# A change to a kernel

A Trainium2 kernel in raw Bass. Each change is traced through the code before it is run; then its result is given, and at the end why.

## The inputs

From the reference program:

~~~python
D_MODEL = 1024
BATCH = 1
SEQ = 1024
DEPTH = 1
SSM_HEADDIM = 64
SSM_HEADS = 16
SSM_INNER = SSM_HEADS * SSM_HEADDIM
SSM_GROUPS = 2
SSM_HPG = SSM_HEADS // SSM_GROUPS
SSM_STATE = 64
CONV_K = 4
CHUNK = 128
CONV_DIM = SSM_INNER + 2 * SSM_GROUPS * SSM_STATE
ATT_HEADS = 8
ATT_HEADDIM = 128
ATT_INNER = ATT_HEADS * ATT_HEADDIM
Q_BLOCK = 128
N_BRANCHES = 2
EPS = 1e-6
IN_SPLITS = (SSM_INNER, CONV_DIM, SSM_HEADS, ATT_INNER, ATT_INNER, ATT_INNER, ATT_INNER, ATT_HEADS, N_BRANCHES * D_MODEL)
IN_COLS = int(sum(IN_SPLITS))
CHUNK_2 = 64
D_MIX = D_MODEL
HEAD_DIM = 64
ATT_WIDTH = 3 * D_MIX // 8
ATT_HEADS_2 = ATT_WIDTH // HEAD_DIM
ATT_PAST_CHUNKS = 8
ATT_BAND = (ATT_PAST_CHUNKS + 1) * CHUNK_2
REL_CLIP = 128
ML_WIDTH = 3 * D_MIX // 8
ML_HEADS = ML_WIDTH // HEAD_DIM
CONV_WIDTH = 4
GLA_WIDTH = D_MIX - ATT_WIDTH - ML_WIDTH
GLA_HEADS = 4
GLA_DV = GLA_WIDTH // GLA_HEADS
GLA_DK = GLA_DV // 2
GLA_KW = GLA_HEADS * GLA_DK
GLA_RANK = 16
GLA_TAU = 16.0
def setup_inputs(seed=0):
    out = dict(first_inputs(seed))
    for name, value in second_inputs(seed + 1).items():
        if name != "x":
            out[name + "_2"] = value
    return out
def setup_inputs(seed=0):
    import zlib
    import numpy as np
    out = dict(_drawn_inputs(seed))
    spreads = {}
    factors = {'b_ada': 6.868,
     'norm_w': 3.819,
     'conv_b': 8.0,
     'd_skip': 129.427,
     'ssm_norm_w': 5.922,
     'b_gate': 21.34,
     'b_alpha_2': 4.986,
     'rel_bias_2': 8.0,
     'ml_norm_g_2': 3.247}
    for name, (base, spread) in spreads.items():
        noise = np.random.default_rng([zlib.crc32(name.encode()), seed]).standard_normal(out[name].shape)
        drawn = base * np.exp(spread * noise) if base else spread * noise
        out[name] = __import__('jax').numpy.asarray(drawn.astype(out[name].dtype))
    for name, factor in factors.items():
        out[name] = (out[name] * factor).astype(out[name].dtype)
    return out
~~~

## The kernel

This version passes the check below. Parts that the changes do not touch are left out, as marked.

~~~python
from contextlib import ExitStack
import concourse.bass as bass
from concourse import mybir
F32 = mybir.dt.float32
F32R = mybir.dt.float32r
ALU = mybir.AluOpType
ACT = mybir.ActivationFunctionType
AX = mybir.AxisListType
P = 128
T = 1024
D = 1024
KT = D // P
NT = T // P
HALF = 512
EPS = 1e-6
MASKED = -1e30
SSM_HEADS, SSM_P, SSM_N, SSM_G = 16, 64, 64, 2
# ... lines 18 to 20 left out
CONV_K = 4
XBC_TILES = (SSM_HEADS * SSM_P + 2 * SSM_G * SSM_N) // P
# ... lines 23 to 30 left out
PAIRS = 3
HD = 64
# ... lines 33 to 35 left out
ML_HEADS = 6
# ... lines 37 to 47 left out
BAND_TILES = 5
BANDW = BAND_TILES * P
REL = 128
VEC1 = {}
VEC2 = {}
def _count(table, sizes):
    at = 0
# ... lines 55 to 58 left out
NVEC1 = _count(VEC1, [("b_ada", 24), ("norm_w", 8), ("conv_w", CONV_K * XBC_TILES), ("conv_b", XBC_TILES),
                      ("ssm_norm_w", 8), ("b_gate", 16), ("final_norm_w", 8), ("c", 8)])
NVEC2 = _count(VEC2, [("norm_g_2", 8), ("conv_w_2", CONV_K * 2 * PAIRS), ("b_alpha_2", 1), ("final_g_2", 8),
                      ("ml_norm_g_2", PAIRS), ("gla_norm_g_2", 2)])
N_SMALL1 = 0
N_XBC = 1
# ... lines 65 to 78 left out
def build(nc, io, out):
    ctx = ExitStack()
    with ctx:
        def psum(name, shape):
            return ctx.enter_context(nc.psum_tensor(name, shape, F32))
        def sem(name):
            return ctx.enter_context(nc.semaphore(name))
        def scratch(name, shape):
            return nc.dram_tensor(name, shape, F32, kind="Internal").ap()
        base = (nc.sbuf_base + 63) // 64 * 64
        big = KT * T * 4
        at_ha, at_ya = base, base + 2 * big
# ... lines 91 to 93 left out
        at_arena = at_const + 5248
        arena_end = nc.sbuf_usable_end
        class Region:
            def __init__(self, at, end):
                self.at, self.end = at, end
            def __call__(self, name, shape, dt=F32):
                size = 4
                for s in shape[1:]:
                    size *= s
                t = nc.alloc_sbuf_tensor_at(name, shape, dt, offset=self.at)
                self.at += (size + 31) // 32 * 32
                assert self.at <= self.end, (name, self.at, self.end)
                return t
        def arena():
            return Region(at_arena, arena_end)
        def ya_region():
            return Region(at_ya, at_ya + 2 * big)
        ha = Region(at_ha, at_ya)
        ha_hi = ha("ha_hi", [P, KT, T], F32R)
        ha_lo = ha("ha_lo", [P, KT, T], F32R)
        ya = ya_region()
# ... lines 115 to 121 left out
        ident = cst("ident", [P, P])
        ones = cst("ones", [P, P])
        causal01 = cst("causal01", [P, P])
        vec1 = cst("vec1", [P, NVEC1])
        vec2 = cst("vec2", [P, NVEC2])
        ada = cst("ada", [P, 24])
        a1 = cst("a1", [P, 8])
        silu_c = cst("silu_c", [P, 8])
# ... lines 130 to 135 left out
        gate_bias2 = cst("gate_bias2", [64, 1])
# ... lines 137 to 143 left out
        acc = psum("acc", [P, 2, 2 * HALF])
        work = psum("work", [P, 4, HALF])
# ... lines 146 to 155 left out
        skew_scr = scratch("skew_scr", [P * 3 * P])
        bias_scr = scratch("bias_scr", [ML_HEADS, P, BANDW])
# ... lines 158 to 162 left out
        acc_free = [sem("acc_free0"), sem("acc_free1")]
        SPLITS = {0: 0, 3: KT, 5: 2 * KT, 7: 3 * KT, 8: 4 * KT, 13: 5 * KT}
        x_hi_done = sem("x_hi_done")
        LO_SPLITS = {0: 0, 7: KT, 13: 2 * KT}
        x_lo_done = sem("x_lo_done")
# ... lines 168 to 175 left out
        def wait_here(eng, s, value):
            eng.wait_ge(s, value)
            if eng not in ticks:
                ticks[eng] = sem(f"tick{len(ticks)}")
            eng.sem_inc(ticks[eng], 1)
        def load_w(sp, n, src, adv=0):
# ... lines 182 to 184 left out
        def split_hi(act, n, adv=0):
            act.wait_ge(w_loaded[n % 2], 16 * (n // 2 + 1) + 16 * adv)
            if n >= 2:
                act.wait_ge(mm_done, n - 1 + 2 * adv)
            act.activation(w_hi[:, n % 2, :, :], w_raw[:, n % 2, :, :], ACT.Copy).then_inc(hi_done, 1)
        def split_lo(dve, n, adv=0):
# ... lines 191 to 201 stand in the diff
                        mm = pe.matmul(acc[:, n % 2, h * HALF:(h + 1) * HALF], w[:, n % 2, k, :],
                                       x[:, k, h * HALF:(h + 1) * HALF],
                                       start=(k == 0 and i == 0), stop=(k == KT - 1 and i == 2))
            mm.then_inc(mm_done, 1)
        def project_part(pe, n, part, m, adv=0):
# ... lines 207 to 219 left out
        def read_half(act, n, half, m, dst, adv=0):
# ... lines 221 to 225 left out
            return act.activation(dst[:, s], acc[:, 0, s], ACT.Copy).then_inc(fill_free, 1)
        def projected(eng, n, adv=0):
            eng.wait_ge(mm_done, n + 1 + 2 * adv)
        def cols(w, off, width=P):
            return w.rearrange("(k p) c -> p k c", p=P)[:, :, bass.ds(off, width)]
        w_in, w_in2 = io["w_in"], io["w_in_2"]
        class Norm:
            squared = sem("norm_squared")
            summed = sem("norm_summed")
            rooted = sem("norm_rooted")
# ... lines 236 to 243 stand in the diff
                self.act_root(act, root)
            def act_root(self, act, root):
                act.wait_ge(self.summed, self.tiles + KT)
                act.activation(root[:, :], work[:, 0:2, :], ACT.Sqrt,
                               bias=eps_col[:, :], scale=1.0 / D).then_inc(self.rooted, 1)
            def pe(self, pe, sq_of):
                for f in range(KT):
                    pe.wait_ge(self.squared, self.tiles + f + 1)
# ... lines 252 to 255 left out
            def dve(self, dve, root, rstd):
                dve.wait_ge(self.rooted, self.use + 1)
                dve.reciprocal(rstd[:, :], root[:, :])
        class Softplus:
# ... lines 260 to 263 left out
            def act(self, act, u, e, relu):
                act.wait_ge(self.ready, self.use + 1)
                act.activation(e, u, ACT.Abs)
                act.activation(relu, u, ACT.Relu)
                act.drain()
                act.activation(e, e, ACT.Exp, scale=-1.0).then_inc(self.exped, 1)
# ... lines 270 to 279 left out
            def dve_series(self, dve, relu, s, s2, p):
                dve.tensor_scalar(p, s2, 1.0 / 15, None, ALU.mult)
                for c in (13, 11, 9, 7, 5, 3):
                    dve.drain()
                    dve.scalar_tensor_tensor(p, p, 1.0 / c, s2, ALU.add, ALU.mult)
                dve.drain()
                dve.scalar_tensor_tensor(p, p, 1.0, s, ALU.add, ALU.mult)
                dve.drain()
                dve.scalar_tensor_tensor(p, p, 2.0, relu, ALU.mult, ALU.add)
        ar = arena()
# ... lines 290 to 316 stand in the diff
                  ("ssm_norm_w", io["ssm_norm_w"]), ("b_gate", io["b_gate"]),
                  ("final_norm_w", io["final_norm_w"]), ("c", io["c"].rearrange("a d -> (a d)"))]
            v2 = [("norm_g_2", io["norm_g_2"].rearrange("a d -> (a d)")),
                  ("conv_w_2", io["conv_w_2"].rearrange("a j c -> (a j c)")),
                  ("b_alpha_2", io["b_alpha_2"].rearrange("a d -> (a d)")), ("final_g_2", io["final_g_2"]),
                  ("ml_norm_g_2", io["ml_norm_g_2"].rearrange("a d -> (a d)")),
                  ("gla_norm_g_2", io["gla_norm_g_2"].rearrange("a d -> (a d)"))]
            for rows, table, vs in ((rows1, VEC1, v1), (rows2, VEC2, v2)):
                for name, src in vs:
                    a, b = table[name]
                    yield rows[a:b, :], src.rearrange("(r p) -> r p", p=P)
        VECS = len(VEC1) + len(VEC2)
# ... lines 329 to 352 stand in the diff
            bg = io["b_gates_2"].rearrange("a (h b) -> (a h) b", b=1)
            act.dma_start(gate_bias2[0:ML_HEADS, :], bg[0:ML_HEADS, :]).then_inc(col_loaded, 16)
            act.dma_start(gate_bias2[32:32 + ML_HEADS, :], bg[ML_HEADS:2 * ML_HEADS, :]).then_inc(col_loaded, 16)
            act.dma_start(w_alpha[64:64 + GLA_RANK, :], io["w_alpha_2"].rearrange("a r k -> (a r) k")).then_inc(col_loaded, 16)
            for w in range(2):
# ... lines 358 to 396 stand in the diff
                    for f in range(4):
# ... lines 398 to 442 stand in the diff
            pool.memset(zero_col[:, :], 0.0)
            pool.memset(eps_col[:, :], EPS)
# ... lines 445 to 447 left out
            pool.affine_select(out=ident[:, :], in_=ident[:, :], compare_op=ALU.not_equal, fill=1.0,
                               base=0, pattern=[[-1, P]], channel_multiplier=1)
# ... lines 450 to 462 stand in the diff
        softplus1 = Softplus(0)
# ... lines 464 to 469 stand in the diff
                load_w(sp, N_XBC + 2, cols(w_in, XBC_OFF + 2 * P + 2 * P * j), adv=j)
# ... lines 471 to 486 stand in the diff
                    act.activation(row(xbc, 2 * j + b), conv_out[:, b, :], ACT.Silu,
                                   bias=dcol(vec1, VEC1, "conv_b", 2 * j + b)).then_inc(conv_silued, 1)
# ... lines 489 to 498 stand in the diff
            for j in range(1, CONV_K):
                dve.drain()
                last = dve.scalar_tensor_tensor(dst, src(j), tap(j), dst, ALU.mult, ALU.add)
# ... lines 502 to 518 stand in the diff
            for c in range(NCHUNK):
                t = slice(c * CHUNK, (c + 1) * CHUNK)
                dve.tensor_tensor_scan(acs[:, t], a[:, t], zero_col[0:SSM_HEADS, :].to_broadcast([SSM_HEADS, CHUNK]),
                                       0.0, ALU.add, ALU.add)
            f = slice(32, 32 + FOX_HEADS)
# ... lines 524 to 543 stand in the diff
            pool.wait_ge(sums_saved, 32)
            end_stage(pool, 1)
        ya = ya_region()
        x_st = ya("x_st", [P, 8, CHUNK])
        bc_st = ya("bc_st", [P, 2, CHUNK])
# ... lines 549 to 591 left out
        def pool_2(pool):
# ... lines 593 to 596 left out
            with pool.Fori(0, NCHUNK) as c:
# ... lines 598 to 614 left out
                pool.tensor_tensor(xskip[:, :, :], x_st[:, :, :],
                                   dskip[:, :].unsqueeze(2).to_broadcast([P, 8, CHUNK]), ALU.mult).then_inc(xskip_done, 1)
# ... lines 617 to 656 left out
        def act_2(act):
# ... lines 658 to 661 left out
            with act.Fori(0, NCHUNK) as c:
                split_hi(act, N_Z + 1, adv=c)
                act.wait_ge(turned2, c + 1)
                act.activation(tok16[:, :, :], work[:, 2, P:P + 32], ACT.Copy).then_inc(tok_ready, 1)
                act.activation(b_tok[:, :], work[:, 2, 0:P], ACT.Copy).then_inc(b_ready, 1)
# ... lines 667 to 679 left out
            for a in range(2):
                act.drain().then_inc(acc_free[a], NCHUNK)
            end_stage(act, 2)
        def dve_2(dve):
# ... lines 684 to 686 left out
            with dve.Fori(0, NCHUNK) as c:
# ... lines 688 to 702 left out
                dve.tensor_tensor(c_dec[:, :, :], e_acs[:, :, :],
                                  bc_st[:, 1, :].unsqueeze(1).to_broadcast([P, HPG, CHUNK]), ALU.mult).then_inc(cdec_done, 1)
# ... lines 705 to 793 left out
        ar = Region(at_arena + 8 * T * 4, arena_end)
        root4 = ar("root4", [P, T])
        rstd4 = ar("rstd4", [P, T])
        ar = arena()
# ... lines 798 to 817 left out
        def act_4(act):
            begin_stage(act, 4)
            norm4.act_root(act, root4)
            with act.Fori(0, 4) as j:
                for b in range(2):
                    split_hi(act, N_MIX1 + b + 1, adv=j)
                    act.wait_ge(g_loaded4[b], 16 * j + 16)
                    act.activation(gate4[:, b, :], gate4[:, b, :], ACT.Sigmoid,
                                   bias=dcol(vec1, VEC1, "b_gate", 2 * j + b)).then_inc(g_sigmoid, 1)
# ... lines 827 to 860 left out
        ar = arena()
# ... lines 862 to 1009 left out
        def dve_5(dve):
# ... lines 1011 to 1014 left out
            def head(h, ahead=True):
# ... lines 1016 to 1051 left out
                dve.wait_ge(x_hi_done, SPLITS[5] + h + 1)
# ... lines 1053 to 1057 left out
        ar = arena()
# ... lines 1059 to 1073 left out
        def act_6(act):
            begin_stage(act, 6)
            with act.Fori(0, 4) as j:
                for b in range(2):
                    split_hi(act, N_MIX2 + b + 1, adv=j)
                    act.wait_ge(g_loaded6[b], 16 * j + 16)
                    act.activation(gate6[:, b, :], gate6[:, b, :], ACT.Sigmoid,
                                   bias=vec1[:, VEC1["b_gate"][0] + 8:VEC1["b_gate"][1]][:, bass.ds(2 * j + b, 1)]
                                   ).then_inc(gate6_done, 1)
            end_stage(act, 6)
        def dve_6(dve):
            begin_stage(dve, 6)
            dve.drain().then_inc(gate6_used, 2)
            with dve.Fori(0, 4) as j:
                for b in range(2):
# ... lines 1089 to 1092 left out
                    dve.tensor_tensor(gate6[:, b, :], acc[:, n % 2, :], gate6[:, b, :], ALU.mult).then_inc(acc_free[n % 2], 1)
# ... lines 1094 to 1107 left out
        ar = Region(at_arena + big, arena_end)
# ... lines 1109 to 1114 left out
        def pe_7(pe):
            begin_stage(pe, 7)
            pe.wait_ge(x_lo_done, LO_SPLITS[7] + KT)
# ... lines 1118 to 1121 left out
        def act_7(act):
            begin_stage(act, 7)
            for k in range(KT):
                act.activation(ha_hi[:, k, :], merged[:, k, :], ACT.Copy).then_inc(x_hi_done, 1)
# ... lines 1126 to 1132 left out
        def dve_7(dve):
            begin_stage(dve, 7)
            dve.drain().then_inc(res_done, 2)
            for k in range(KT):
                dve.wait_ge(x_hi_done, SPLITS[7] + k + 1)
                dve.tensor_tensor(ha_lo[:, k, :], merged[:, k, :], ha_hi[:, k, :].bitcast(F32),
                                  ALU.subtract).then_inc(x_lo_done, 1)
            with dve.Fori(0, 4) as j:
                for b in range(2):
# ... lines 1142 to 1145 left out
                    dve.scalar_tensor_tensor(row(x1, 2 * j + b), acc[:, n % 2, :], ada[:, 16:24][:, bass.ds(2 * j + b, 1)],
                                             xt_tile[:, b, :], ALU.mult, ALU.add).then_inc(acc_free[n % 2], 1)
# ... lines 1148 to 1156 left out
        ar = arena()
# ... lines 1158 to 1180 left out
        def act_8(act):
            begin_stage(act, 8)
            norm8.act(act, x1, sq8, root8)
            for f in range(KT):
                act.wait_ge(x1_done, f + 1)
                if f >= 2:
                    act.wait_ge(norm9.summed, norm9.tiles + f - 1)
                act.activation(sq8[:, f % 2, :], x1[:, f, :], ACT.Square).then_inc(norm9.squared, 1)
            norm9.act_root(act, root9)
            for f in range(KT):
                act.wait_ge(v8_done, f + 1)
                act.activation(ha_hi[:, f, :], v8[:, f % 2, :], ACT.Copy).then_inc(x_hi_done, 1)
            end_stage(act, 8)
        def dve_8(dve):
# ... lines 1195 to 1202 left out
            for f in range(KT):
                dve.scalar_tensor_tensor(v8[:, f % 2, :], x1[:, f, :], vec2[:, VEC2["norm_g_2"][0] + f:][:, 0:1],
                                         rstd9[:, :], ALU.mult, ALU.mult).then_inc(v8_done, 1)
                dve.wait_ge(x_hi_done, SPLITS[8] + f + 1)
# ... lines 1207 to 1240 stand in the diff
        B_tok = keep("B_tok", [P, NT, 8])
        em_tok = keep("em_tok", [P, NT, 8])
        PAD = 3
        nxt = keep("nxt", [P, 4, T + 8])
        nxt_t = nxt[:, :, PAD:PAD + T]
        at_arena2 = keep.at
# ... lines 1247 to 1255 stand in the diff
        softplus_ml, softplus_al = Softplus(1), Softplus(2)
        gates_read, alpha_mul, m_ready, em_ready = sem("gates_read"), sem("alpha_mul"), sem("m_ready"), sem("em_ready")
        ab_ready, turned9 = sem("ab_ready"), sem("turned9")
# ... lines 1259 to 1263 left out
        def act_9(act):
            begin_stage(act, 9)
            def silu_gate(n, i):
                split_hi(act, n + 1)
                projected(act, n)
                act.activation(y2[:, i, :], acc[:, n % 2, :], ACT.Silu).then_inc(acc_free[n % 2], 1)
# ... lines 1270 to 1281 left out
            act.activation(em9[:, :], m9[:, :], ACT.Exp, scale=-1.0).then_inc(em_ready, 1)
            projected(act, N_GG)
            act.activation(y2[:, 6, :], acc[:, N_GG % 2, :], ACT.Silu).then_inc(acc_free[N_GG % 2], 1)
# ... lines 1285 to 1288 left out
            for i in range(4):
# ... lines 1290 to 1292 left out
                act.activation(nxt_t[:, i, :], acc[:, n % 2, :], ACT.Copy).then_inc(acc_free[n % 2], 1)
# ... lines 1294 to 1316 left out
        def dve_9(dve):
# ... lines 1318 to 1321 left out
            dve.tensor_scalar(spm["u"][:, :], acc[32:64, N_SMALL2 % 2, :], gate_bias2[32:64, :], -1.0, ALU.add,
                              ALU.mult).then_inc(acc_free[N_SMALL2 % 2], 1)
# ... lines 1324 to 1337 left out
            dve.tensor_tensor_scan(m9[:, :], lf[:, :], ig9[:, :], 0.0, ALU.add, ALU.max).then_inc(m_ready, 1)
# ... lines 1339 to 1351 left out
            for c in range(NCHUNK):
                dve.tensor_tensor_scan(b_gla[:, c, 1:1 + CHUNK], la[:, c * CHUNK:(c + 1) * CHUNK],
                                       zero_col[:, :].to_broadcast([P, CHUNK]), 0.0, ALU.add, ALU.add)
            for i in range(4):
                split_lo(dve, N_BAND + i + 1)
            end_stage(dve, 9)
        def pool_9(pool):
# ... lines 1359 to 1364 stand in the diff
            end_stage(pool, 9)
        ar = Region(at_arena2, arena_end)
# ... lines 1367 to 1372 left out
        ar = Region(at_ya, at_ya + big)
# ... lines 1374 to 1405 left out
        def pe_10(pe):
            begin_stage(pe, 10)
            with pe.Fori(0, PAIRS) as p:
                def fill(q):
                    project_part(pe, N_BAND + 4 + q // 4, q % 4, FILLS + 4 * p + q // 4, adv=2 * p)
                def scores(u):
                    m, r = divmod(u, 2)
                    k0 = m + 1 - band_tiles(u)
                    for c, a, b in band_chunks(u):
                        if c >= 2:
                            pe.wait_ge(logits_done, C5 + BC * p + c - 1)
                        pe.matmul(work[:, c % 2, 0:(b - a) * P], bq[r * HD:(r + 1) * HD, m * P:(m + 1) * P],
                                  bk[r * HD:(r + 1) * HD, (k0 + a) * P:(k0 + b) * P], start=True, stop=True).then_inc(qk_done, 1)
# ... lines 1419 to 1459 left out
        def act_10(act):
            begin_stage(act, 10)
            with act.Fori(0, PAIRS) as p:
# ... lines 1463 to 1472 left out
                act.activation(bv_tok[:, :, :], work[:, 2:4, :], ACT.Copy).then_inc(v_ready, 1)
                act.wait_ge(taken, V5 + p + 1)
                exps(0)
                for u in range(BU):
# ... lines 1477 to 1480 left out
                    for c, a, b in band_chunks(u):
                        act.wait_ge(p_turned, C5 + BC * p + c + 1)
                        act.activation(band_pt[:, u % 2, a:b, :], work[:, 2 + c % 2, 0:(b - a) * P], ACT.Copy).then_inc(p_copied, 1)
# ... lines 1484 to 1487 left out
        def dve_10(dve):
            begin_stage(dve, 10)
            dve.drain().then_inc(band_gated, 1)
            with dve.Fori(0, PAIRS) as p:
# ... lines 1492 to 1496 left out
                for u in range(BU):
# ... lines 1498 to 1500 left out
                    for c, a, b in band_chunks(u):
                        dve.wait_ge(qk_done, C5 + BC * p + c + 1)
                        dve.scalar_tensor_tensor(band_p[:, u % 2, a * P:b * P], work[:, c % 2, 0:(b - a) * P], HD_SCALE,
                                                 band_bias[:, u % 2, BANDW - w + a * P:BANDW - w + b * P],
                                                 ALU.mult, ALU.add).then_inc(logits_done, 1)
# ... lines 1506 to 1513 left out
                dve.tensor_tensor(att_tok[:, :, :], acc[:, 1, :].rearrange("p (u d) -> p u d", d=HD),
                                  band_inv[:, :].unsqueeze(2).to_broadcast([P, BU, HD]), ALU.mult).then_inc(tok_done, 1)
# ... lines 1516 to 1519 left out
        ar = Region(at_arena2, arena_end)
# ... lines 1521 to 1528 left out
        ar = Region(at_ya, at_ya + big)
# ... lines 1530 to 1535 left out
        ar = Region(at_arena2 + 20 * T + 512, arena_end)
# ... lines 1537 to 1545 left out
        def pt_row(jb):
            at = jb * NT - jb * (jb - 1) // 2
# ... lines 1548 to 1715 left out
        ar = Region(at_arena2, arena_end)
# ... lines 1717 to 1780 left out
        def pe_12(pe):
            begin_stage(pe, 12)
            pe.wait_ge(nxt_ready, NXT_READY)
            for c in range(NCHUNK):
                for i in range(2):
                    at = c * 2 + i
# ... lines 1787 to 1982 left out
        ar = Region(at_arena, arena_end)
# ... lines 1984 to 2119 left out
def kernel(**inputs):
# ... lines 2121 to 2126 left out
    io = {name: nc.dram_tensor(f"in_{name}", a.shape, F32, kind="ExternalInput").ap() for name, a in arrays.items()}
# ... lines 2128 to 2131 left out
~~~

## The check

Each version is built for the chip and then run in the instruction-level simulator with its race detector on. The run must end, and the outputs must be finite and agree with the reference within bounds. A version can fail by a data race, a semaphore race, a deadlock, NaN or inf, wrong values, a read of memory that it has not written, or a refusal by the build. The simulator fills memory that was never written with NaN and refuses most reads of bytes that still belong to an earlier tile. The race detector takes semaphore waits and drains, with what follows from them, as order. Queue order serves between TensorE's matmuls and transposes, except in the row-tile case below; on another engine it does not order a compute instruction's write after an earlier compute instruction's read, whatever the distance. It also counts as data races, when nothing orders them, two engines on one PSUM bank and 32-partition quadrant, reads included; two matmuls from different row tiles of one tiling mode into one bank and quadrant; and two Pool instructions in which different Q7 cores both read or both write the same 16 partitions, the cores being counted from each operand's start partition. A wait on an engine's compute instruction covers its earlier compute instructions. Most reads of SBUF or PSUM bytes last written under another tensor's name are refused, padding included.

## Change 1, to the kernel above

~~~diff
--- before.py
+++ after.py
@@ -191,11 +191,13 @@
             dve.wait_ge(hi_done, n + 1 + 2 * adv)
             dve.tensor_tensor(w_lo[:, n % 2, :, :], w_raw[:, n % 2, :, :],
                               w_hi[:, n % 2, :, :].bitcast(F32), ALU.subtract).then_inc(lo_done, 1)
-        def project(pe, n, x_hi, x_lo, adv=0):
+        def project(pe, n, x_hi, x_lo, adv=0, after=None):
             pe.wait_ge(lo_done, n + 1 + 2 * adv)
             if n >= 2:
                 pe.wait_ge(acc_free[n % 2], n // 2 + adv)
             for k in range(KT):
+                if after is not None:
+                    pe.wait_ge(x_lo_done, after + k + 1)
                 passes = [(w_hi, x_hi), (w_hi, x_lo), (w_lo, x_hi)]
                 for i, (w, x) in enumerate(passes):
                     for h in range(2):
@@ -236,8 +238,9 @@
             def __init__(self, use):
                 self.use = use
                 self.tiles = use * KT
-            def act(self, act, x, sq, root):
+            def act(self, act, x, sq, root, beside=lambda f: None):
                 for f in range(KT):
+                    beside(f)
                     if f >= 2:
                         act.wait_ge(self.summed, self.tiles + f - 1)
                     act.activation(sq[:, f % 2, :], x[:, f, :], ACT.Square).then_inc(self.squared, 1)
@@ -290,27 +293,28 @@
         x_tok = ar("x_tok", [P, NT, D])
         sq0 = ar("sq0", [P, 2, T])
         rstd0 = ar("rstd0", [P, T])
-        v0 = ar("v0", [P, 1, T])
-        root0 = Region(at_arena, arena_end)("root0", [P, T])
-        v0b = Region(at_arena + 4096, arena_end)("v0b", [P, 2, T])
+        rows1 = ar("rows1", [P, P])
+        rows2 = ar("rows2", [P, P])
+        xn = arena()("xn", [P, KT, T])
+        root0 = Region(at_arena + big, arena_end)("root0", [P, T])
+        h_tile = Region(at_arena + big, arena_end)("h_tile", [P, 2, T])
         xt = Region(at_ya, at_ya + big)("xt", [P, KT, T])
-        w_ada = Region(at_ha, at_ha + 3 * big + big)("w_ada_lo", [P, 5, 3 * D])
-        w_ada_b = Region(at_ya + big, at_ya + 2 * big)("w_ada_hi", [P, 2, 3 * D])
-        w_ada_c = Region(at_arena, arena_end)("w_ada_last", [P, 1, 3 * D])
-        rows1 = Region(at_ya + big + 24576, at_ya + 2 * big)("rows1", [P, P])
-        rows2 = Region(at_ya + big + 25088, at_ya + 2 * big)("rows2", [P, P])
-        x_loaded = [sem(f"x_loaded{i}") for i in range(4)]
-        vec_loaded, col_loaded, ada_loaded = sem("vec_loaded"), sem("col_loaded"), sem("ada_loaded")
-        ada_last = sem("ada_last")
+        w_ada = Region(at_ha, at_ya)("w_ada", [P, KT, 2 * D])
+        w_ada_g = Region(at_ya + big, at_ya + 2 * big)("w_ada_g", [P, KT, D])
+        shift_sum, scale_sum, gate_sum = w_ada[:, 0, 0:D], w_ada[:, 0, D:2 * D], w_ada_g[:, 0, :]
+        pair_loaded = [sem(f"pair_loaded{i}") for i in range(4)]
+        vec_loaded, col_loaded = sem("vec_loaded"), sem("col_loaded")
         consts = sem("consts")
-        zeroed = sem("zeroed")
         vec_turned, vec_ready = sem("vec_turned"), sem("vec_ready")
         xt_turned = sem("xt_turned")
         xt_act, xt_dve = sem("xt_act"), sem("xt_dve")
         silu_c_done, ada_mul = sem("silu_c_done"), sem("ada_mul")
+        slice_scaled = sem("slice_scaled")
+        pool_steps = sem("pool_steps")
+        dve_steps = sem("dve_steps")
+        XN_DVE = 5
         xt_saved = sem("xt_saved")
         norm0 = Norm(0)
-        v0_scaled, v0_shifted = sem("v0_scaled"), sem("v0_shifted")
         def vec_sources():
             v1 = [("b_ada", io["b_ada"]), ("norm_w", io["norm_w"]),
                   ("conv_w", io["conv_w"].rearrange("j c -> (j c)")), ("conv_b", io["conv_b"]),
@@ -329,24 +333,27 @@
         def sp_0(sp):
             x = io["x"].rearrange("a (t p) d -> p (a t) d", p=P)
             for i in range(NT):
-                sp.dma_start(x_tok[:, i, :], x[:, i, :]).then_inc(x_loaded[i // 2], 16)
+                sp.dma_start(x_tok[:, i, :], x[:, i, :]).then_inc(pair_loaded[i // 2], 16)
+            sp.wait_ge(vec_loaded, 16 * VECS)
             wa = io["w_ada"].rearrange("(k p) c -> p k c", p=P)
-            for k in range(5):
-                sp.dma_start(w_ada[:, k, :], wa[:, k, :]).then_inc(ada_loaded, 16)
-            for k in range(2):
-                sp.dma_start(w_ada_b[:, k, :], wa[:, 5 + k, :]).then_inc(ada_loaded, 16)
-            sp.wait_ge(xt_turned, 2 * NT)
-            sp.dma_start(w_ada_c[:, 0, :], wa[:, 7, :]).then_inc(ada_last, 16)
+            for k in range(KT):
+                if k % 2 == 0:
+                    sp.wait_ge(pair_loaded[k // 2], 32)
+                sp.dma_start(w_ada[:, k, :], wa[:, k, 0:2 * D]).then_inc(pair_loaded[k // 2], 16)
             sp.dma_start(w_raw[:, 0, :, 0:32], cols(w_in, DT_OFF, 32)).then_inc(w_loaded[0], 16)
             sp.dma_start(w_raw[:, 0, :, 32:P], cols(w_in, F_OFF, P - 32)).then_inc(w_part, 16)
             load_w(sp, N_XBC, cols(w_in, XBC_OFF))
+            for k in range(KT):
+                if k % 2 == 0:
+                    sp.wait_ge(pair_loaded[k // 2], 64)
+                sp.dma_start(w_ada_g[:, k, :], wa[:, k, 2 * D:3 * D]).then_inc(pair_loaded[k // 2], 16)
             sp.wait_ge(xt_act, NT)
             sp.wait_ge(xt_dve, NT)
             sp.dma_start(xt_scr, xt[:, :, :]).then_inc(xt_saved, 16)
         def act_0(act):
             for dst, src in vec_sources():
                 act.dma_start(dst, src).then_inc(vec_loaded, 16)
-            act.wait_ge(zeroed, 1)
+            act.wait_ge(consts, 1)
             act.dma_start(sp_bias[0:SSM_HEADS, :], io["dt_bias"].rearrange("(h a) -> h a", a=1)).then_inc(col_loaded, 16)
             act.dma_start(sp_bias[32:32 + FOX_HEADS, :], io["b_f"].rearrange("(h a) -> h a", a=1)).then_inc(col_loaded, 16)
             act.dma_start(neg_a[:, :], io["a_log"].rearrange("(h a) -> h a", a=1)).then_inc(col_loaded, 16)
@@ -358,39 +365,53 @@
                 ds = io["d_skip"].rearrange("(t w) -> w t", w=2)[w, :]
                 act.dma_start(dskip[64 * w:64 * w + 64, :], ds.partition_broadcast(64),
                               allow_slow_non_contiguous=True).then_inc(col_loaded, 16)
+            def copy_xt(i):
+                act.wait_ge(xt_turned, 2 * i + 1)
+                act.activation(xt[:, 0:4, i * P:(i + 1) * P], acc[:, i % 2, 0:HALF], ACT.Copy).then_inc(xt_act, 1)
+            for i in range(NT // 2):
+                copy_xt(i)
             act.wait_ge(vec_turned, 1)
             act.activation(vec1[:, :], work[:, 0, 0:NVEC1], ACT.Copy)
             act.activation(vec2[:, :], work[:, 1, 0:NVEC2], ACT.Copy).then_inc(vec_ready, 1)
             act.drain()
             act.activation(silu_c[:, :], vec1[:, VEC1["c"][0]:VEC1["c"][1]], ACT.Silu).then_inc(silu_c_done, 1)
+            for i in range(NT // 2, NT):
+                copy_xt(i)
+            act.drain()
+            act.wait_ge(xt_dve, NT)
+            def scale_slice(k, w, count):
+                act.wait_ge(pair_loaded[k // 2], count)
+                act.activation(w[:, k, 0:D], w[:, k, 0:D], ACT.Copy, scale=silu_c[:, k:k + 1]).then_inc(slice_scaled, 1)
+            norm0.act(act, xt, sq0, root0, beside=lambda f: f >= 2 and scale_slice(f - 2, w_ada, 64))
+            for k in range(KT - 2, KT):
+                scale_slice(k, w_ada, 64)
             act.wait_ge(col_loaded, 16 * 8)
             act.activation(neg_a[:, :], neg_a[:, :], ACT.Exp)
             act.drain()
             act.activation(neg_a[:, :], neg_a[:, :], ACT.Copy, scale=-1.0)
-            for i in range(NT):
-                act.wait_ge(xt_turned, 2 * i + 1)
-                act.activation(xt[:, 0:4, i * P:(i + 1) * P], acc[:, i % 2, 0:HALF], ACT.Copy).then_inc(xt_act, 1)
-            act.drain()
-            act.wait_ge(xt_dve, NT)
-            norm0.act(act, xt, sq0, root0)
             act.wait_ge(w_part, 16)
-            split_hi(act, 0)
+            split_hi(act, N_SMALL1)
+            for k in range(KT // 2):
+                scale_slice(k, w_ada_g, 96)
+            act.wait_ge(dve_steps, 3)
             for f in range(KT):
-                act.wait_ge(v0_scaled, f + 1)
-                if f >= 2:
-                    act.wait_ge(x_lo_done, f - 1)
-                act.activation(v0b[:, f % 2, :], v0[:, 0, :], ACT.Identity, bias=ada[:, f:f + 1]).then_inc(v0_shifted, 1)
-                act.drain()
-                act.activation(ha_hi[:, f, :], v0b[:, f % 2, :], ACT.Copy).then_inc(x_hi_done, 1)
+                if f == XN_DVE:
+                    act.wait_ge(pool_steps, 2)
+                act.activation(ha_hi[:, f, :], xn[:, f, :], ACT.Identity, scale=a1[:, f:f + 1],
+                               bias=ada[:, f:f + 1]).then_inc(x_hi_done, 1)
+            split_hi(act, N_XBC)
+            for k in range(KT // 2, KT):
+                scale_slice(k, w_ada_g, 96)
             end_stage(act, 0)
         def pe_0(pe):
             pe.wait_ge(consts, 1)
-            pe.wait_ge(vec_loaded, 16 * VECS)
-            pe.transpose(work[:, 0, 0:NVEC1], rows1[0:NVEC1, :], ident[0:NVEC1, 0:NVEC1])
-            pe.transpose(work[:, 1, 0:NVEC2], rows2[0:NVEC2, :], ident[0:NVEC2, 0:NVEC2]).then_inc(vec_turned, 1)
             for i in range(NT):
+                if i == NT // 2:
+                    pe.wait_ge(vec_loaded, 16 * VECS)
+                    pe.transpose(work[:, 0, 0:NVEC1], rows1[0:NVEC1, :], ident[0:NVEC1, 0:NVEC1])
+                    pe.transpose(work[:, 1, 0:NVEC2], rows2[0:NVEC2, :], ident[0:NVEC2, 0:NVEC2]).then_inc(vec_turned, 1)
                 if i % 2 == 0:
-                    pe.wait_ge(x_loaded[i // 2], 32)
+                    pe.wait_ge(pair_loaded[i // 2], 32)
                 for g in range(2):
                     if i >= 2:
                         pe.wait_ge(xt_dve if g else xt_act, i - 1)
@@ -398,45 +419,60 @@
                         mm = pe.transpose(acc[:, i % 2, g * HALF + f * P:g * HALF + (f + 1) * P],
                                           x_tok[:, i, (4 * g + f) * P:(4 * g + f + 1) * P], ident[:, :])
                     mm.then_inc(xt_turned, 1)
-            pe.wait_ge(ada_loaded, 16 * 7)
-            pe.wait_ge(ada_last, 16)
-            pe.wait_ge(silu_c_done, 1)
-            for m in range(24):
-                for k in range(KT):
-                    w = w_ada[:, k, :] if k < 5 else w_ada_b[:, k - 5, :] if k < 7 else w_ada_c[:, 0, :]
-                    mm = pe.matmul(work[:, 2, m:m + 1], w[:, m * P:(m + 1) * P], silu_c[:, k:k + 1],
-                                   start=(k == 0), stop=(k == KT - 1))
-            mm.then_inc(ada_mul, 1)
             pe.wait_ge(vec_ready, 1)
             norm0.pe(pe, lambda f: sq0[:, f % 2, :])
+            pe.wait_ge(pool_steps, 1)
+            sum_columns(pe, shift_sum, 0)
+            pe.wait_ge(dve_steps, 1)
+            sum_columns(pe, scale_sum, KT).then_inc(ada_mul, 1)
+            project(pe, N_SMALL1, ha_hi, ha_lo, after=LO_SPLITS[0])
             end_stage(pe, 0)
+        def sum_columns(pe, x, m0):
+            for m in range(KT):
+                mm = pe.matmul(work[:, 2, m0 + m:m0 + m + 1], x[:, m * P:(m + 1) * P], ones[:, 0:1], start=True, stop=True)
+            return mm
         def dve_0(dve):
             for i in range(NT):
                 dve.wait_ge(xt_turned, 2 * i + 2)
                 dve.tensor_copy(xt[:, 4:8, i * P:(i + 1) * P],
                                 acc[:, i % 2, HALF:2 * HALF].rearrange("p (f t) -> p f t", f=4)).then_inc(xt_dve, 1)
+            dve.wait_ge(silu_c_done, 1)
+            for k in range(KT):
+                if k % 2 == 0:
+                    dve.wait_ge(pair_loaded[k // 2], 64)
+                w, c = w_ada[:, k, D:2 * D], silu_c[:, k:k + 1]
+                if k == 0:
+                    dve.tensor_scalar(scale_sum, w, c, None, ALU.mult)
+                else:
+                    dve.drain()
+                    e = dve.scalar_tensor_tensor(scale_sum, w, c, scale_sum, ALU.mult, ALU.add)
+            e.then_inc(dve_steps, 1)
+            norm0.dve(dve, root0, rstd0)
+            dve.drain().then_inc(dve_steps, 1)
+            dve.wait_ge(xt_act, NT)
+            for f in range(XN_DVE):
+                dve.tensor_tensor(xn[:, f, :], xt[:, f, :], rstd0[:, :], ALU.mult)
+            split_lo(dve, N_SMALL1)
             dve.wait_ge(ada_mul, 1)
             dve.wait_ge(vec_ready, 1)
-            dve.tensor_tensor(ada[:, :], work[:, 2, 0:24], vec1[:, VEC1["b_ada"][0]:VEC1["b_ada"][1]], ALU.add)
+            dve.tensor_tensor(ada[:, 0:16], work[:, 2, 0:16], vec1[:, VEC1["b_ada"][0]:VEC1["b_ada"][0] + 16], ALU.add)
             dve.drain()
             dve.scalar_tensor_tensor(a1[:, :], ada[:, 8:16], 1.0, vec1[:, VEC1["norm_w"][0]:VEC1["norm_w"][1]],
                                      ALU.add, ALU.mult)
-            norm0.dve(dve, root0, rstd0)
-            dve.drain()
-            dve.wait_ge(xt_act, NT)
-            split_lo(dve, 0)
+            dve.drain().then_inc(dve_steps, 1)
             for f in range(KT):
-                if f >= 1:
-                    dve.wait_ge(v0_shifted, f)
-                dve.scalar_tensor_tensor(v0[:, 0, :], xt[:, f, :], a1[:, f:f + 1], rstd0[:, :],
-                                         ALU.mult, ALU.mult).then_inc(v0_scaled, 1)
-                dve.wait_ge(x_hi_done, f + 1)
-                dve.tensor_tensor(ha_lo[:, f, :], v0b[:, f % 2, :], ha_hi[:, f, :].bitcast(F32),
+                if f == XN_DVE:
+                    dve.wait_ge(pool_steps, 2)
+                dve.tensor_scalar(h_tile[:, f % 2, :], xn[:, f, :], a1[:, f:f + 1], ada[:, f:f + 1], ALU.mult, ALU.add)
+                dve.wait_ge(x_hi_done, SPLITS[0] + f + 1)
+                dve.drain()
+                dve.tensor_tensor(ha_lo[:, f, :], h_tile[:, f % 2, :], ha_hi[:, f, :].bitcast(F32),
                                   ALU.subtract).then_inc(x_lo_done, 1)
+            split_lo(dve, N_XBC)
             end_stage(dve, 0)
         def pool_0(pool):
             pool.memset(sp_bias[:, :], 0.0)
-            pool.memset(gate_bias2[:, :], 0.0).then_inc(zeroed, 1)
+            pool.memset(gate_bias2[:, :], 0.0)
             pool.memset(ident[:, :], 0.0)
             pool.memset(ones[:, :], 1.0)
             pool.memset(causal01[:, :], 1.0)
@@ -450,13 +486,27 @@
             pool.affine_select(out=causal01[:, :], in_=causal01[:, :], compare_op=ALU.is_ge, fill=0.0,
                                base=0, pattern=[[1, P]], channel_multiplier=-1)
             pool.drain().then_inc(consts, 1)
+            sum_slices(pool, shift_sum, w_ada, 0)
+            pool.drain().then_inc(pool_steps, 1)
+            pool.wait_ge(xt_act, NT)
+            pool.wait_ge(xt_dve, NT)
+            pool.wait_ge(dve_steps, 2)
+            for f in range(XN_DVE, KT):
+                pool.tensor_tensor(xn[:, f, :], xt[:, f, :], rstd0[:, :], ALU.mult)
+            pool.drain().then_inc(pool_steps, 1)
             end_stage(pool, 0)
+        def sum_slices(pool, total, w, before):
+            for k in range(1, KT):
+                pool.wait_ge(slice_scaled, before + k + 1)
+                pool.drain()
+                pool.tensor_tensor(total, total, w[:, k, 0:D], ALU.add)
         ar = arena()
         xbc = ar("xbc", [P, XBC_TILES, T])
         spt = ar("spt", [64, T])
         acs = ar("acs", [SSM_HEADS, T])
-        ya = ya_region()
+        ya = Region(at_ya + big + T * 4, at_ya + 2 * big)
         sp1 = {k: ya(f"sp1_{k}", [64, T]) for k in ("u", "e", "relu", "s", "s2", "p")}
+        ya = Region(at_ya, at_ya + big)
         conv_in = ya("conv_in", [P, 2, T + 8])
         conv_out = ya("conv_out", [P, 2, T])
         fcum = ya("fcum", [64, T])
@@ -464,6 +514,7 @@
         pad_zeroed = sem("pad_zeroed")
         conved, conv_silued = sem("conved"), sem("conv_silued")
         sums_ready, sums_saved = sem("sums_ready"), sem("sums_saved")
+        series = ya("series", [64, KT])
         def sp_1(sp):
             with sp.Fori(0, XBC_TILES // 2 - 1) as j:
                 load_w(sp, N_XBC + 1, cols(w_in, XBC_OFF + P + 2 * P * j), adv=j)
@@ -471,16 +522,14 @@
             load_w(sp, N_Z - 1, cols(w_in, XBC_OFF + (XBC_TILES - 1) * P))
         def act_1(act):
             begin_stage(act, 1)
-            act.wait_ge(xt_saved, 16)
             act.drain().then_inc(conv_silued, 2)
-            split_hi(act, N_XBC)
             softplus1.act(act, sp1["u"][:, :], sp1["e"][:, :], sp1["relu"][:, :])
+            act.wait_ge(pad_zeroed, 1)
             with act.Fori(0, XBC_TILES // 2) as j:
                 for b in range(2):
                     n = N_XBC + b
                     split_hi(act, n + 1, adv=j)
                     projected(act, n, adv=j)
-                    act.wait_ge(pad_zeroed, 1)
                     act.wait_ge(conved, 2 * j + b + 1)
                     act.activation(conv_in[:, b, 3:3 + T], acc[:, n % 2, :], ACT.Copy).then_inc(acc_free[n % 2], 1)
                     act.wait_ge(conved, 2 * j + b + 3)
@@ -489,10 +538,11 @@
             end_stage(act, 1)
         def pe_1(pe):
             begin_stage(pe, 1)
-            project(pe, N_SMALL1, ha_hi, ha_lo)
             with pe.Fori(0, XBC_TILES // 2) as j:
                 for b in range(2):
                     project(pe, N_XBC + b, ha_hi, ha_lo, adv=j)
+            pe.wait_ge(pool_steps, 3)
+            sum_columns(pe, gate_sum, 2 * KT).then_inc(ada_mul, 1)
             end_stage(pe, 1)
         def conv_taps(dve, dst, src, tap):
             dve.tensor_scalar(dst, src(0), tap(0), None, ALU.mult)
@@ -502,17 +552,26 @@
             return last
         def dve_1(dve):
             begin_stage(dve, 1)
-            dve.wait_ge(xt_saved, 16)
             dve.drain().then_inc(conved, 2)
-            split_lo(dve, N_XBC)
             projected(dve, N_SMALL1)
             dve.wait_ge(col_loaded, 16 * 8)
             dve.tensor_scalar(sp1["u"][:, :], acc[0:64, 0, :], sp_bias[:, :], sp_sign[:, :], ALU.add,
                               ALU.mult).then_inc(acc_free[0], 1)
             dve.drain().then_inc(softplus1.ready, 1)
             softplus1.dve_ratio(dve, *(sp1[k][:, :] for k in ("e", "s", "s2")))
-            softplus1.dve_series(dve, *(sp1[k][:, :] for k in ("relu", "s", "s2")), spt[:, :])
-            dve.drain()
+            dve.drain().then_inc(dve_steps, 1)
+            def tiles(j):
+                for b in range(2):
+                    n = N_XBC + b
+                    split_lo(dve, n + 1, adv=j)
+                    dve.wait_ge(acc_free[n % 2], n // 2 + 1 + j)
+                    dve.wait_ge(conv_silued, 2 * j + b + 1)
+                    conv_taps(dve, conv_out[:, b, :], lambda k: conv_in[:, b, k:k + T],
+                              lambda k: vec1[:, VEC1["conv_w"][0] + k * XBC_TILES:][:, bass.ds(2 * j + b, 1)]
+                              ).then_inc(conved, 1)
+            with dve.Fori(0, 3) as j:
+                tiles(j)
+            dve.wait_ge(pool_steps, 4)
             a = sp1["u"][0:SSM_HEADS, :]
             dve.tensor_scalar(a, spt[0:SSM_HEADS, :], neg_a[:, :], None, ALU.mult)
             dve.drain()
@@ -524,20 +583,33 @@
             dve.tensor_tensor_scan(fcum[f, :], spt[f, :], zero_col[f, :].to_broadcast([FOX_HEADS, T]),
                                    0.0, ALU.add, ALU.add)
             dve.drain().then_inc(sums_ready, 1)
-            with dve.Fori(0, XBC_TILES // 2) as j:
-                for b in range(2):
-                    n = N_XBC + b
-                    split_lo(dve, n + 1, adv=j)
-                    dve.wait_ge(acc_free[n % 2], n // 2 + 1 + j)
-                    dve.wait_ge(conv_silued, 2 * j + b + 1)
-                    conv_taps(dve, conv_out[:, b, :], lambda k: conv_in[:, b, k:k + T],
-                              lambda k: vec1[:, VEC1["conv_w"][0] + k * XBC_TILES:][:, bass.ds(2 * j + b, 1)]
-                              ).then_inc(conved, 1)
+            with dve.Fori(3, XBC_TILES // 2) as j:
+                tiles(j)
+            dve.wait_ge(ada_mul, 2)
+            dve.tensor_tensor(ada[:, 16:24], work[:, 2, 16:24], vec1[:, VEC1["b_ada"][0] + 16:VEC1["b_ada"][1]], ALU.add)
             end_stage(dve, 1)
         def pool_1(pool):
             begin_stage(pool, 1)
             pool.wait_ge(xt_saved, 16)
             pool.memset(conv_in[:, :, 0:3], 0.0).then_inc(pad_zeroed, 1)
+            for i in range(KT):
+                pool.memset(series[:, i:i + 1], 1.0 / (2 * i + 1))
+            sum_slices(pool, gate_sum, w_ada_g, KT)
+            pool.drain().then_inc(pool_steps, 1)
+            pool.wait_ge(dve_steps, 4)
+            relu, s, s2, p = (sp1[k][:, :] for k in ("relu", "s", "s2", "p"))
+            term = [series[:, i:i + 1].to_broadcast([64, T]) for i in range(KT)]
+            pool.tensor_tensor(p, s2, term[KT - 1], ALU.mult)
+            for i in range(KT - 2, -1, -1):
+                pool.drain()
+                pool.tensor_tensor(p, p, term[i], ALU.add)
+                pool.drain()
+                pool.tensor_tensor(p, p, s2 if i else s, ALU.mult)
+            pool.drain()
+            pool.tensor_tensor(p, p, p, ALU.add)
+            pool.drain()
+            pool.tensor_tensor(spt[:, :], p, relu, ALU.add)
+            pool.drain().then_inc(pool_steps, 1)
             pool.wait_ge(sums_ready, 1)
             pool.dma_start(acs_scr, acs[:, :]).then_inc(sums_saved, 16)
             pool.dma_start(fcum_scr, fcum[32:32 + FOX_HEADS, :]).then_inc(sums_saved, 16)
@@ -1207,34 +1279,8 @@
                 dve.tensor_tensor(ha_lo[:, f, :], v8[:, f % 2, :], ha_hi[:, f, :].bitcast(F32), ALU.subtract)
                 dve.drain()
             end_stage(dve, 8)
-        ar = Region(v8_end := ar.at, arena_end)
-        bias_rows = ar("bias_rows", [P, 3 * P])
-        bias_tile = ar("bias_tile", [P, BANDW])
-        bias_moved = sem("bias_moved")
-        rel_rev = io["rel_bias_2"].rearrange("a h r -> (a h) r")
         def pool_8(pool):
             begin_stage(pool, 8)
-            with pool.Fori(0, ML_HEADS) as h:
-                pool.dma_start(bias_rows[:, P - 1:3 * P - 1],
-                               rel_rev[bass.ds(h, 1), 0:2 * P].rearrange("a r -> (a r)").partition_broadcast(P)
-                               ).then_inc(bias_moved, 16)
-                wait_here(pool, bias_moved, 64 * h + 16)
-                pool.tensor_copy(bias_rows[:, 0:P - 1], bias_rows[:, P - 1:P].to_broadcast([P, P - 1]))
-                pool.tensor_copy(bias_rows[:, 3 * P - 1:3 * P], bias_rows[:, P - 1:P])
-                pool.tensor_copy(bias_tile[:, 0:3 * P], bias_rows[:, P - 1:P].to_broadcast([P, 3 * P]))
-                pool.drain()
-                pool.dma_start(skew_scr.rearrange("(q w) -> q w", w=3 * P), bias_rows[:, :]).then_inc(bias_moved, 16)
-                wait_here(pool, bias_moved, 64 * h + 32)
-                pool.dma_start(bias_tile[:, 3 * P:BANDW],
-                               skew_scr[P - 1:P - 1 + P * (3 * P - 1)].rearrange("(q w) -> q w", w=3 * P - 1)[:, 0:2 * P]
-                               ).then_inc(bias_moved, 16)
-                wait_here(pool, bias_moved, 64 * h + 48)
-                pool.memset(bias_tile[0:HD, BANDW - HD:BANDW], MASKED)
-                pool.memset(bias_tile[HD:P, 0:HD], MASKED)
-                pool.drain()
-                pool.dma_start(bias_scr[bass.ds(h, 1), :, :].rearrange("a q w -> q (a w)"), bias_tile[:, :]
-                               ).then_inc(bias_moved, 16)
-                wait_here(pool, bias_moved, 64 * h + 64)
             end_stage(pool, 8)
         b_gla = Region(at_arena, arena_end)("b_gla", [P, NCHUNK, 1 + CHUNK])
         keep = Region(at_arena + (NCHUNK * (1 + CHUNK) * 4 + 31) // 32 * 32, arena_end)
@@ -1247,9 +1293,13 @@
         y2 = Region(at_ya + big, at_ya + 2 * big)("y2", [P, KT, T])
         ar = Region(at_arena2, arena_end)
         spa = {k: ar(f"spa_{k}", [P, T]) for k in ("u", "e", "relu", "s", "s2", "p")}
-        ga_t = ar("ga_t", [P, T])
+        bias_rows = ar("bias_rows", [P, 3 * P])
+        bias_tile = ar("bias_tile", [P, BANDW])
+        bias_moved = sem("bias_moved")
+        rel_rev = io["rel_bias_2"].rearrange("a h r -> (a h) r")
         ar = Region(at_ya, at_ya + big)
         spm = {k: ar(f"spm_{k}", [32, T]) for k in ("u", "e", "relu", "s", "s2", "p")}
+        ga_t = Region(ar.at, at_ya + big)("ga_t", [P, T])
         ig9 = ar("ig9", [32, T])
         f9 = ar("f9", [32, T])
         m9, em9 = spm["relu"], spm["s2"]
@@ -1359,6 +1409,27 @@
             begin_stage(pool, 9)
             pool.memset(b_gla[:, :, 0:1], 0.0)
             pool.memset(nxt[:, :, 0:PAD], 0.0)
+            with pool.Fori(0, ML_HEADS) as h:
+                pool.dma_start(bias_rows[:, P - 1:3 * P - 1],
+                               rel_rev[bass.ds(h, 1), 0:2 * P].rearrange("a r -> (a r)").partition_broadcast(P)
+                               ).then_inc(bias_moved, 16)
+                wait_here(pool, bias_moved, 64 * h + 16)
+                pool.tensor_copy(bias_rows[:, 0:P - 1], bias_rows[:, P - 1:P].to_broadcast([P, P - 1]))
+                pool.tensor_copy(bias_rows[:, 3 * P - 1:3 * P], bias_rows[:, P - 1:P])
+                pool.tensor_copy(bias_tile[:, 0:3 * P], bias_rows[:, P - 1:P].to_broadcast([P, 3 * P]))
+                pool.drain()
+                pool.dma_start(skew_scr.rearrange("(q w) -> q w", w=3 * P), bias_rows[:, :]).then_inc(bias_moved, 16)
+                wait_here(pool, bias_moved, 64 * h + 32)
+                pool.dma_start(bias_tile[:, 3 * P:BANDW],
+                               skew_scr[P - 1:P - 1 + P * (3 * P - 1)].rearrange("(q w) -> q w", w=3 * P - 1)[:, 0:2 * P]
+                               ).then_inc(bias_moved, 16)
+                wait_here(pool, bias_moved, 64 * h + 48)
+                pool.memset(bias_tile[0:HD, BANDW - HD:BANDW], MASKED)
+                pool.memset(bias_tile[HD:P, 0:HD], MASKED)
+                pool.drain()
+                pool.dma_start(bias_scr[bass.ds(h, 1), :, :].rearrange("a q w -> q (a w)"), bias_tile[:, :]
+                               ).then_inc(bias_moved, 16)
+                wait_here(pool, bias_moved, 64 * h + 64)
             pool.wait_ge(ab_ready, 1)
             pool.dma_start(ml_a_scr, spm["s"][0:8, :]).then_inc(sums_saved, 16)
             pool.wait_ge(sums_saved, 48)
~~~

### Trace

1. Hunks in order.
- `project` gains `after`: per-k waits on `x_lo_done`.
- `Norm.act` gains `beside`.
- Stage 0 buffers: `xn` at the arena base (32 KiB, over `x_tok`), `root0` and `h_tile` at arena+big, `rows1/rows2` after `rstd0`, `w_ada` [P,8,2D] over `ha`, `w_ada_g` [P,8,D] in upper `ya`. New semaphores are `pair_loaded`, `slice_scaled`, `pool_steps`, `dve_steps`.
- sp_0: loads reordered. act_0: copies, slice scaling, hi split. pe_0: vector transposes mid-loop, `sum_columns`, project 0. dve_0: scale sum, xn 0-4, ada, a1, h_tile, ha_lo. pool_0: shift sum, xn 5-7.
- Stage 1: `sp1_*` moves to at_ya+big+4096, `series` is new, the softplus series goes to Pool, the gate sum to Pool and PE, and the scans sit between two DVE loops.
- Bias-table work moves from pool_8 to pool_9; `ga_t` moves to the lower `ya`.

2. `pair_loaded[i]` counts. The x pair gives 32, the two w_ada slices 64, the w_ada_g slices 96. SP waits 32 before adding slices k=0,1 and 64 before adding the gate slices. PE waits `pair_loaded[i // 2], 32`. Could a w_ada increment meet it early? SP has waited for 32 first, so no. Act waits 64 and 96 with the same guard. DVE waits 64 at even k only, covering both slices. These counts close.

3. Is `w_ada` over `ha` sized right? 8*2048*4 = 64 KiB = 2*big. `w_ada_g` is 32 KiB at at_ya+big, and `xt` is at at_ya. Disjoint. The rows used to live in upper `ya` and now follow `rstd0` in the arena: x_tok 32K, sq0 8K (arena+32K..40K), rstd0 40K..44K, rows1 and rows2 to 45K. `root0` at arena+big is 32K..36K, and `h_tile` is 32K..40K. Both overlap `sq0`.

4. Does `root0` overwrite `sq0` safely? `sq0[:,0]` occupies 32K..36K. `act_root` waits `self.summed, self.tiles + KT`, so PE has read every square. ACT's own Square writes precede PE's reads, hence are ordered. `h_tile[:,0]` overlays `root0`: DVE writes it after its own `reciprocal` read of root0. `dve.drain().then_inc(dve_steps, 1)` stands between. `h_tile[:,1]` overlays `sq0[:,1]`, read by PE before `summed`, and DVE waited `rooted`. Closed.

5. `xn` over `x_tok` (0..32K). DVE writes `xn[:, f]` after `dve.wait_ge(xt_act, NT)` and its own copies. PE's reads of x_tok ended before xt_turned 16, which its copies awaited. Pool waits xt_act and xt_dve. Closed.

6. Act's slice scaling. `scale_slice(k, w_ada, 64)` writes `w[:, k, 0:D]` from the lower columns with `silu_c[:, k:k+1]`. Act's silu_c write is followed by `act.drain()` before `norm0.act`. The input and output are in place within one instruction. DVE takes columns D:2D with silu_c after `silu_c_done`. Column D..2D of slice 0 becomes the running sum: k=0 writes, later k reads after drain. Closed. Does a drain precede k=1? The `else` branch drains.

7. `sum_slices(pool, shift_sum, w_ada, 0)`: k=1 waits slice_scaled 2, k=7 waits 8. `total` is slice 0, scaled by increment 1. The order of increments is f=2..7 for k=0..5, then k=6,7. The gate slices raise it to 9..16, and pool_1 uses before=KT, so k=7 waits 16. `slice_scaled` has one incrementing engine. The gate's slice 0 is increment 9 and k=1 waits 10. Closed.

8. Can stage 0 deadlock? Act in norm0.act: f=2 calls scale_slice(0) waiting pair_loaded[0]≥64, needing SP. SP waits `vec_loaded, 16 * VECS`, issued by act at its start. x loads have no wait. PE at i=4 waits vec_loaded. Act's copies for i<4 need PE's turns for 0..3, which need xt_act and xt_dve i-1. Then vec_turned arrives at PE i=4, before its transposes, so act proceeds. SP's loads into `w_ada` over `ha` are unhindered. The body of `load_w` is in left-out lines; w_raw slot 1 was free before too.

9. The stage's later half. DVE: scale sum → dve_steps 1 → norm0.dve waits rooted → drain, dve_steps 2. The first increment `e.then_inc` and the second drain are both DVE. Then xn 0-4, split_lo(0) waits hi_done 1, given by act's split_hi(N_SMALL1) after w_part. Act reaches this after col_loaded and the neg_a work. Then DVE waits ada_mul 1, which PE gives after pool_steps 1 and dve_steps 1. Pool's step 1 needs slice_scaled 8, which precedes. Act waits dve_steps 3 after four gate slices (pair_loaded[0..1] 96). SP's gate loads follow `load_w(sp, N_XBC...)`, without any stage-0 wait on compute. No cycle.

10. Does `ha_hi` overwrite `w_ada` too early? Act's write of ha_hi[:, f] covers w_ada bytes 0..32K, i.e. slices 0-3; ha_lo covers slices 4-7. Readers of w_ada: Pool (slices 1-7 columns 0:D), PE (`shift_sum`, `scale_sum`), DVE. Act waited dve_steps 3, after DVE's `wait_ge(ada_mul, 1)`, after PE's sums, after pool_steps 1. All are ordered. The ada and a1 reads by act are covered by DVE's drain.

11. Act reads xn 0-4 from DVE, covered by dve_steps 3; xn 5-7 by pool_steps 2. DVE's own xn reads follow drains. DVE reads `ada`/`a1` after the drain. h_tile[:, f%2] rewritten at f+2 after DVE's read at f: `dve.drain()` at f+1 stands between. The wait `SPLITS[0] + f + 1` matches act. Is h rounded alike? Act computes scale*x+bias as one fused operation, DVE by two roundings; ha_lo is the DVE value minus ha_hi, so hi+lo equals h_tile to rounding. Fine.

12. PE's project(0, after=0): waits lo_done 1, then x_lo_done k+1. x_hi is covered through DVE's wait. `acc[:,0]` was read by the copies of xt for i=6; act and DVE copies finished: PE passed norm0.pe, whose squares follow act's xt_dve wait and drain. PSUM collision: work[:,2] is written by PE in sum_columns (after norm's 0:2 banks) and read by DVE after ada_mul; project uses acc. `sum_columns` with start=True per column: each column is a lone matmul, no accumulation, so cleared bits do no harm. `ones[:, 0:1]` is a [128,1] moving operand, fp32 both. Output has D columns 128 as M: fine. `work[:, 0]` and `work[:, 1]` transposes precede vec_ready, which PE awaits before the norm writes.

13. Act's split_hi(N_XBC): n=1, w_loaded[1] ≥16. DVE's split_lo follows. lo_done becomes 2. Stage 1 project n=1 adv=0 waits 2. Loop split_hi(n+1) starts at n=2, adv: mm_done ≥1, fine. SP's sp_1 reloads slot 0 under left-out load_w waits, unchanged.

14. Stage 1 space. Upper `ya`+4096: six [64,T] at 4 KiB = 24 KiB, ending 28K of 32K. Slice 0 of `w_ada_g` (`gate_sum`) holds 0..4K and is untouched. But slices 1-7 occupy 4K..32K, and `sp1` overlays slices 1..6. Who orders the overwriting? DVE writes `sp1["u"]` (slice 1 bytes) after `projected(dve, N_SMALL1)` in stage 1. Pool reads `w_ada_g[:, 1, 0:D]` in `sum_slices(pool, gate_sum, w_ada_g, KT)`, now in pool_1, after `xt_saved` and memsets.

15. Is anything making DVE wait for that Pool sum before writing u? dve_1: `begin_stage`, drain, `projected`, `col_loaded`, then the `tensor_scalar` into `sp1["u"]`. begin_stage orders it after stage 0 only; the Pool's sum is in stage 1, incrementing pool_steps to 3, which only PE awaits. Act writes `e` and `relu` (slices 2, 3) after `softplus1.ready`. Unless w_ada_g's layout differs: is w_ada_g[:, k, 0:D] at k*4096 bytes? Shape [P, KT, D], D=1024, 4 bytes: yes. u is at offset 4096..8192 on partitions 0..63, exactly slice 1. So DVE's write and Pool's read touch the same bytes.

16. Could Pool's sum be ordered by another route? Act's `pad_zeroed` wait comes after `softplus1.act`, and pad_zeroed is incremented before the sum anyway. DVE's only pool wait is `pool_steps, 4`, after the tiles. The begin_stage body is left out; a stage barrier cannot cover instructions later on Pool's own queue. So DVE's write of u races with Pool's read of slice 1, and e, relu, s, s2 with slices 2-5. Values would also be corrupted: Pool first waits for the xt_saved DMA and does serial adds, while DVE's u write comes soon. Reading sp1 bytes under `w_ada_g` would also be a stale-name read.

17. Which name is met? The race detector reports an unordered pair on any schedule. Pool needs xt_saved (32 KiB per partition DMA, issued after xt copies and likely done), then memset [P,2,3], eight memsets, and seven adds of 1024 columns at about 2.6 cycles each. DVE's u is written right after begin_stage plus projected. Slice 1's add comes early, slices 2-5 later, so the overlap is real.

18. Remaining places. `series` sits after fcum in lower `ya` (8K+8K+4K plus a little), over `xt`, after xt_saved. fcum and conv_out are written after chains through pad_zeroed: DVE's conv_out waits acc_free from act, after pad_zeroed. Pool's softplus steps use drains. `acc_free[0]` order is unchanged. pool_9's `bias_rows` after six spa tiles takes the old ga_t space roughly (4096 against 1536+2560 = 4096 bytes). ga_t shares bytes with ig9 at `ar.at` in lower ya; the lines that hold their uses are left out.

19. Weighing. The certain fault is the unordered reuse of `w_ada_g` slices by `sp1_*` in stage 1, Pool's reads against DVE's and ACT's writes. The ga_t/ig9 overlap is undecided and later. Forecast: a data race in stage 1.

Verdict before the run: it fails with a data race (chance of passing: 7 in 100).

### Result

The version failed with a data race.

~~~text
RaceCondition: Single-core race (core 0)
READ(w_ada_g_82) without proper synchronization with prior op WRITE(sp1_u_86) which is DVE instruction #43, but this READ is only synchronized with DVE instructions through #42.
Prior Instruction I-6153 : DVE TensorScalarPtr wait:S[col_loaded]>=128 out=[dt.float32@sp1_u_86_set:[[1024, 64], [1, 1024]]] in=[dt.float32@acc_set:[[2048, 64], [1, 1024]], dt.float32@sp_bias_67_set:[[1, 64], [1, 1]], dt.float32@sp_sign_68_set:[[1, 64], [1, 1]]] op0=AluOpType.add reverse0=False op1=AluOpType.mult reverse1=False apply_transpose=False is_tensor_scalar_addr=False is_scalar_tensor_tensor=False is_tensor_tensor_scan=False negate_second_output=False  update:S[acc_free0]++1
Current Instruction I-7906 :  PL TensorTensor out=[dt.float32@w_ada_g_82_set:[[8192, 128], [1, 1024]]] in=[dt.float32@w_ada_g_82_set:[[8192, 128], [1, 1024]], dt.float32@w_ada_g_82_set+1024:[[8192, 128], [1, 1024]]] op=AluOpType.add 
~~~

## Trying a fix

Step 15 found it: `sp1_u_86` is DVE #43, the Pool read covers DVE only through #42, and operand `w_ada_g_82_set+1024` is slice 1. DVE must wait for the drained gate sum, `pool_steps` 3; one wait also covers the later `e`, `relu`, `s`, `s2` writes.

~~~diff
--- before.py
+++ after.py
@@ -555,4 +555,5 @@
             dve.drain().then_inc(conved, 2)
             projected(dve, N_SMALL1)
+            dve.wait_ge(pool_steps, 3)
             dve.wait_ge(col_loaded, 16 * 8)
             dve.tensor_scalar(sp1["u"][:, :], acc[0:64, 0, :], sp_bias[:, :], sp_sign[:, :], ALU.add,
~~~

Pool's third `pool_steps` increment rides on a drain after all gate-slice reads, so DVE's `u` write follows them, and ACT's `e` and `relu` follow `softplus1.ready`. Pool reaches that drain on `xt_saved` and `slice_scaled` alone within the printed stage 1 body, so no cycle appears; the fourth increment comes later through `dve_steps` 4. The open risk is the moved bias work and `ga_t` over `ig9` in stage 9, where deciding lines are left out. Chance of passing: 77 in 100.

The patched version passed the check.

The run confirms that the wait on `pool_steps` 3 closes the race and brings no deadlock; no chip ran the patched version. It cures the fault. It gives up the overlap of Pool's gate sum with DVE's bias add and the softplus steps behind it. Moving that sum ahead of Pool's own `xt_saved` wait, with DVE's wait kept, would shorten the chain of waits (not run).

## Why change 1 failed

Bytes may be written under a new name only when every read and write under the old one is ordered before; between engines that takes a wait, direct or through a chain. Before the change, `sp1` lay over `xt`, and `dve.wait_ge(xt_saved, 16)` in `dve_1` stood ahead of the first write. The change moved `sp1` and dropped that wait without one for the new neighbour.

On a chip. A chip could be harmed too, depending on timing: the page "Trainium Architecture — The Big Picture" of the Trainium skill calls unsynchronised concurrent access to the same memory a real hazard. Softplus inputs summed in place of gate weights would corrupt the gate values (not run).

The trace in hindsight. The forecast was right. Step 14 decided it by matching the `sp1` offset to slices 1 to 6, and steps 15 and 16 closed the other routes. The bodies of `begin_stage` and `end_stage` were left out, so steps 15 and 16 rested on the Pool read standing later in Pool's queue. Step 10's list of `w_ada` readers leaves out Pool's read of slice 0 as `total` and ACT's own scaling reads; the chain of waits that the step gives orders these too. The stale-name read of step 16 is the same overlap and is gone in the patched version. The `ga_t` and `ig9` overlap that step 18 left open stands unchanged in the patched version, so the check accepts it.

To carry over. When a change places new buffers over one that another engine still uses, find in which stage that last use sits, and look for a chain of waits from it to the first write of each new buffer; a stage boundary does not cover a use issued after it.
